# A change to a kernel

A Trainium2 kernel in Tile. Each change is traced through the code before it is run; then its result is given, and at the end why.

## The inputs

From the reference program:

~~~python
D_MODEL = 1024
BATCH = 1
SEQ = 512
DEPTH = 2
N_EVEN = (DEPTH + 1) // 2
N_ODD = DEPTH // 2
ATTN_HEADS = 4
QK_DIM = 64
V_DIM = 2 * QK_DIM
ATTN_WIDTH = ATTN_HEADS * V_DIM
Q_BLOCK = 128
LRU_WIDTH = D_MODEL // 2
LRU_HEADS = 4
LRU_HEAD_DIM = LRU_WIDTH // LRU_HEADS
CONV_WIDTH = 4
LRU_C = 8.0
LRU_MIN_RAD = 0.9
LRU_MAX_RAD = 0.999
Q_COLS = ATTN_HEADS * 2 * QK_DIM
K_COLS = ATTN_HEADS * 2 * QK_DIM
V_COLS = ATTN_WIDTH
IN_COLS = Q_COLS + K_COLS + V_COLS + 2 * LRU_WIDTH
MIX_WIDTH = ATTN_WIDTH + LRU_WIDTH
FOURIER_GROUPS = 4
FOURIER_GROUP_DIM = D_MODEL // FOURIER_GROUPS
D_FF = -(-8 * D_MODEL // (3 * 256)) * 256
EPS = 1e-6
kernel_name = 'hybrid_diffattn_rglru_fnet_encoder'
_drawn_inputs = setup_inputs
def setup_inputs(seed: int = 0) -> dict:
    key = jax.random.key(seed)
    ks = jax.random.split(key, 24)
    f32 = jnp.float32
    D = D_MODEL
    nrm = lambda k, shape, s: jax.random.normal(k, shape, f32) * s
    gain = lambda k, shape: 1.0 + 0.05 * jax.random.normal(k, shape, f32)
    rad2 = jax.random.uniform(ks[20], (N_EVEN, 2, LRU_WIDTH), f32,
                              LRU_MIN_RAD ** 2, LRU_MAX_RAD ** 2)
    a0 = jnp.sqrt(rad2)
    return {
        'x': jax.random.normal(ks[0], (BATCH, SEQ, D), f32),
        'ln_mix_pre': gain(ks[1], (DEPTH, D)),
        'ln_mix_post': gain(ks[2], (DEPTH, D)),
        'ln_ffn_pre': gain(ks[3], (DEPTH, D)),
        'ln_ffn_post': gain(ks[4], (DEPTH, D)),
        'w_in': nrm(ks[5], (N_EVEN, D, IN_COLS), D ** -0.5),
        'w_mix_out': nrm(ks[6], (N_EVEN, MIX_WIDTH, D), MIX_WIDTH ** -0.5),
        'lambda_q1': nrm(ks[7], (N_EVEN, QK_DIM), 0.1),
        'lambda_k1': nrm(ks[8], (N_EVEN, QK_DIM), 0.1),
        'lambda_q2': nrm(ks[9], (N_EVEN, QK_DIM), 0.1),
        'lambda_k2': nrm(ks[10], (N_EVEN, QK_DIM), 0.1),
        'attn_subln': gain(ks[11], (N_EVEN, V_DIM)),
        'conv_w': nrm(ks[12], (N_EVEN, CONV_WIDTH, LRU_WIDTH), CONV_WIDTH ** -0.5),
        'conv_b': nrm(ks[13], (N_EVEN, LRU_WIDTH), 0.01),
        'lru_w_a': nrm(ks[14], (N_EVEN, 2, LRU_HEADS, LRU_HEAD_DIM, LRU_HEAD_DIM), LRU_HEAD_DIM ** -0.5),
        'lru_b_a': nrm(ks[15], (N_EVEN, 2, LRU_WIDTH), 0.01),
        'lru_w_i': nrm(ks[16], (N_EVEN, 2, LRU_HEADS, LRU_HEAD_DIM, LRU_HEAD_DIM), LRU_HEAD_DIM ** -0.5),
        'lru_b_i': nrm(ks[17], (N_EVEN, 2, LRU_WIDTH), 0.01),
        'lru_lambda': jnp.log(a0) - jnp.log1p(-a0),
        'w_fourier_out': nrm(ks[18], (N_ODD, D, D), D ** -0.5),
        'w_ffn_gate': nrm(ks[19], (DEPTH, D, D_FF), D ** -0.5),
        'w_ffn_up': nrm(ks[21], (DEPTH, D, D_FF), D ** -0.5),
        'w_ffn_down': nrm(ks[22], (DEPTH, D_FF, D), D_FF ** -0.5),
    }
def setup_inputs(seed=0):
    import zlib
    import numpy as np
    out = dict(_drawn_inputs(seed))
    spreads = {}
    factors = {'lambda_q2': 5.371,
     'lambda_k2': 26.618,
     'lru_b_a': 51.938,
     'lru_b_i': 31.575,
     'lambda_q1': 64.0,
     'lambda_k1': 64.0}
    for name, (base, spread) in spreads.items():
        noise = np.random.default_rng([zlib.crc32(name.encode()), seed]).standard_normal(out[name].shape)
        drawn = base * np.exp(spread * noise) if base else spread * noise
        out[name] = __import__('jax').numpy.asarray(drawn.astype(out[name].dtype))
    for name, factor in factors.items():
        out[name] = (out[name] * factor).astype(out[name].dtype)
    return out
~~~

## The kernel

This version passes the check below.

~~~python
import math
from contextlib import ExitStack
import numpy as np
import concourse.bass as bass
import concourse.tile as tile
from concourse import mybir
from concourse._compat import with_exitstack
from concourse.masks import make_identity
F32 = mybir.dt.float32
F32R = mybir.dt.float32r
AF = mybir.ActivationFunctionType
ALU = mybir.AluOpType
AX = mybir.AxisListType
P = 128
D = 1024
S = 512
NT = S // P
KD = D // P
DFF = 2816
NF = DFF // P
HEADS = 4
QK = 64
EPS = 1e-6
LAM_INIT = 0.2
LRU_C = 8.0
NTILE = 33
NRAW = 3
LO_POOL = (8,9,10,11,12,13,48,50,52,54)
HI_DVE = (4,5,6)
@with_exitstack
def encoder_kernel(
    ctx: ExitStack,
    tc: tile.TileContext,
    x, ln_mix_pre, ln_mix_post, ln_ffn_pre, ln_ffn_post, w_in, w_mix_out,
    lambda_q1, lambda_k1, lambda_q2, lambda_k2, attn_subln, conv_w, conv_b,
    lru_w_a, lru_b_a, lru_w_i, lru_b_i, lru_lambda, w_fourier_out,
    w_ffn_gate, w_ffn_up, w_ffn_down, alibi, dft_pos, dft_ch,
    out,
):
    nc = tc.nc
    V, A, G, T = nc.vector, nc.scalar, nc.gpsimd, nc.tensor
    const = ctx.enter_context(tc.tile_pool(name="const", bufs=1))
    xpool = ctx.enter_context(tc.tile_pool(name="xpool", bufs=1))
    hpool = ctx.enter_context(tc.tile_pool(name="hpool", bufs=1))
    gpool = ctx.enter_context(tc.tile_pool(name="gpool", bufs=2))
    raws = ctx.enter_context(tc.tile_pool(name="raws", bufs=NRAW))
    tiles = ctx.enter_context(tc.tile_pool(name="tiles", bufs=NTILE))
    small = ctx.enter_context(tc.tile_pool(name="small", bufs=8))
    dram = ctx.enter_context(tc.tile_pool(name="dram", bufs=1, space=bass.MemoryType.DRAM))
    psum = ctx.enter_context(tc.tile_pool(name="psum", bufs=8, space=bass.MemoryType.PSUM))
    uid = [0]
    def nm(s):
        uid[0] += 1
        return f"{s}_{uid[0]}"
    def tile1k(name, dtype=F32):
        return tiles.tile([P, 1024], dtype, name=nm(name), tag="t")
    def pair(name, dtype=F32):
        t_ = tile1k(name, dtype)
        return t_[:, 0:S], t_[:, S:2 * S]
    def bank(name):
        return psum.tile([P, S], F32, name=nm(name), tag="ps")
    def sm(name, n=1):
        return small.tile([P, n], F32, name=nm(name), tag=f"sm{n}")
    def f(ap):
        return ap.bitcast(F32)
    def order_after(ins, others):
        for b in others:
            tc.add_manual_dep(
                ins.ins, b.ins.name,
                mybir.DependencyInfo(mybir.DependencyClass.NoSync, mybir.DependencyReason.DATA),
                reason="order",
            )
    sets = {"name": None, "prev": [], "cur": []}
    def act(out_, in_, func, name, **kw):
        ins = A.activation(out_, in_, func, **kw)
        if sets["name"] != name:
            sets.update(name=name, prev=sets["cur"], cur=[])
        order_after(ins, sets["prev"])
        sets["cur"].append(ins)
        return ins
    def split(hi, lo, src, hi_eng=A, lo_eng=V):
        if hi_eng is A:
            A.copy(hi, src)
        else:
            hi_eng.tensor_copy(hi, src)
        lo_eng.tensor_tensor(out=lo, in0=src, in1=f(hi), op=ALU.subtract)
    def mm3(ps, l, r, start, stop, **kw):
        T.matmul(ps, lhsT=l[0], rhs=r[0], start=start, stop=False, **kw)
        T.matmul(ps, lhsT=l[0], rhs=r[1], start=False, stop=False, **kw)
        T.matmul(ps, lhsT=l[1], rhs=r[0], start=False, stop=stop, **kw)
    def gbc(ap, l, name, eng=G, after=None):
        g = gpool.tile([P, D], F32, name=nm(name), tag="g")
        d = eng.dma_start(g, ap[l:l + 1, :].broadcast_to([P, D]))
        if after is not None:
            order_after(d, [after])
        return g
    xt = [xpool.tile([P, D], F32, name=f"x{t}", tag=f"x{t}") for t in range(NT)]
    def load_x(t, n=1):
        for i in range(n):
            sl = slice(i * D // n, (i + 1) * D // n)
            nc.sync.dma_start(xt[t][:, sl], x[t * P:(t + 1) * P, sl])
    load_x(0, 2)
    grow = tile1k("grow")[0:1, :]
    nc.scalar.dma_start(grow, ln_mix_pre[0:1, :])
    units = []
    def unit_cols(ap, c0):
        return ("c", ap[:, c0:c0 + 256].rearrange("(kt p) f -> p kt f", p=P))
    def unit_rows(ap, r0):
        return ("r", ap[r0:r0 + 256, :].rearrange("(kt p) f -> p kt f", p=P))
    for u in (4, 5, 6, 7, "lru", 0, 2, 1, 3, 8, 9):
        if u == "lru":
            units.append(("l", None))
        else:
            units.append(unit_cols(w_in, u * 256))
    for u in (0, 2, 3, 1):
        units.append(unit_rows(w_mix_out, u * 256))
    def ffn_units(l):
        for u in range(NF // 2):
            units.append(unit_cols(w_ffn_gate[l], u * 256))
            units.append(unit_cols(w_ffn_up[l], u * 256))
        for u in range(NF // 2):
            units.append(unit_rows(w_ffn_down[l], u * 256))
    ffn_units(0)
    wfold = dram.tile([D, D], F32, name="wfold")
    for u in range(4):
        units.append(unit_rows(wfold, u * 256))
    ffn_units(1)
    prepped = {}
    emitted = [0]
    consumed = [0]
    def prep_half():
        i = emitted[0]
        if i >= len(units):
            return
        kind, ap = units[i]
        halves = prepped.setdefault(i, [])
        h = len(halves)
        raw = raws.tile([P, 1024], F32, name=nm("raw"), tag="raw")
        if kind == "c":
            nc.sync.dma_start(raw.rearrange("p (k c) -> p k c", c=256), ap[:, 4 * h:4 * h + 4, :])
        elif kind == "r":
            nc.sync.dma_start(raw, ap[:, h, :])
        else:
            nc.sync.dma_start(raw.rearrange("p (dh j) -> p dh j", j=P),
                              (lru_w_a, lru_w_i)[h].rearrange("d h i j -> i (d h) j"))
        hi, lo = tile1k("whi", F32R), tile1k("wlo", F32R)
        split(hi, lo, raw, hi_eng=V if i in HI_DVE else A, lo_eng=G if i in LO_POOL else V)
        halves.append((hi, lo))
        if h:
            emitted[0] += 1
    rowx = {}
    def row_index(name, base, first):
        ix = const.tile([P, 1], mybir.dt.int32, name="ix" + name)
        G.iota(ix, pattern=[[0, 1]], base=base, channel_multiplier=-1)
        G.memset(ix[0:1, :], first)
        rowx[name] = bass.IndirectOffsetOnAxis(ap=ix, axis=0)
    def gather(tile_, rows_, ix):
        G.indirect_dma_start(out=tile_, out_offset=None, in_=rows_, in_offset=ix)
    def fold_w(g):
        a, b, c = (tile1k("fold") for _ in range(3))
        nc.sync.dma_start(a, w_fourier_out[g * 256:g * 256 + P, :])
        gather(b, w_fourier_out, rowx["w%d" % g])
        G.memset(b[0:1, :], 0.0)
        V.tensor_tensor(out=c, in0=a, in1=b, op=ALU.add)
        V.tensor_tensor(out=a, in0=a, in1=b, op=ALU.subtract)
        for z, w in enumerate((c, a)):
            G.dma_start(wfold[g * 256 + z * P:g * 256 + (z + 1) * P, :], w)
    def prep_one():
        prep_half()
        prep_half()
    last_unit = [len(units)]
    def next_unit(ahead=3):
        i = consumed[0]
        consumed[0] += 1
        while emitted[0] <= i + ahead and emitted[0] < last_unit[0]:
            prep_one()
        return prepped.pop(i)
    def wcol(unit, kt, c0, n):
        hi, lo = unit[kt // 4]
        o = (kt % 4) * 256 + c0
        return hi[:, o:o + n], lo[:, o:o + n]
    ident = const.tile([P, P], F32, name="ident")
    make_identity(nc, ident)
    junk = const.tile([P, S], F32, name="junk")
    for g in range(4):
        row_index("w%d" % g, g * 256 + 256, g * 256)
    row_index("c", 256, 0)
    row_index("d", P, P)
    row_index("oc", S, 256)
    row_index("od", 384, 384)
    mhalf = const.tile([P, 4], F32, name="mhalf")
    V.memset(mhalf, -0.5)
    RD = 1.0 / math.sqrt(D)
    def inv_rms(ssa, ssb):
        m0, m, r = sm("m"), sm("m"), sm("r")
        V.tensor_scalar(out=m0, in0=ssa, scalar1=EPS, scalar2=None, op0=ALU.add)
        V.tensor_tensor(out=m, in0=ssb, in1=m0, op=ALU.add)
        G.tensor_tensor(out=r, in0=m, in1=mhalf[:, 0:1], op=ALU.pow)
        return r
    def pre_stats(t, junk):
        ss = [sm("ss"), sm("ss")]
        for h in range(2):
            A.activation(junk[h], xt[t][:, h * S:(h + 1) * S], AF.Square, scale=RD, accum_out=ss[h])
        return inv_rms(ss[0], ss[1])
    hn = {}
    def new_hn():
        hn["hi"] = hpool.tile([P, KD, S], F32R, name=nm("hnhi"), tag="hnhi")
        hn["lo"] = hpool.tile([P, KD, S], F32R, name=nm("hnlo"), tag="hnlo")
    def hns(kt, c0=0, n=S):
        return hn["hi"][:, kt, c0:c0 + n], hn["lo"][:, kt, c0:c0 + n]
    xn = {}
    def pre_norm(t, g):
        xs_ = pair("xn")
        r = pre_stats(t, xs_)
        for h in range(2):
            sl = slice(h * S, (h + 1) * S)
            V.scalar_tensor_tensor(out=xs_[h], in0=xt[t][:, sl], scalar=r, in1=g[h] if isinstance(g, list) else g[:, sl], op0=ALU.mult, op1=ALU.mult)
        xn[t] = xs_
    def turn_x(t):
        for h, xh in enumerate(xn.pop(t)):
            pt = bank("pT")
            for k in range(4):
                T.transpose(pt[:, k * P:(k + 1) * P], xh[:, k * P:(k + 1) * P], ident)
            dst = slice(t * P, (t + 1) * P)
            pv = pt.rearrange("p (k c) -> p k c", c=P)
            split(hn["hi"][:, h * 4:h * 4 + 4, dst], hn["lo"][:, h * 4:h * 4 + 4, dst], pv)
    def post_norm(t, ps, g, eng=V):
        ys = pair("y")
        ss = [sm("ss"), sm("ss")]
        for h in range(2):
            eng.tensor_tensor(out=ys[h], in0=ps[h], in1=g[:, h * S:(h + 1) * S], op=ALU.mult)
            A.activation(junk, ps[h], AF.Square, scale=RD, accum_out=ss[h])
        r = inv_rms(ss[0], ss[1])
        for h in range(2):
            sl = slice(h * S, (h + 1) * S)
            V.scalar_tensor_tensor(out=xt[t][:, sl], in0=ys[h], scalar=r, in1=xt[t][:, sl], op0=ALU.mult, op1=ALU.add)
    def proj_tok(ks, lhs, chunk, tail, finish, late=None, hook=None, spare=False):
        ps = [[bank("pj"), bank("pj")] for _ in range(NT)]
        nk = len(ks)
        ws = {}
        ls = {}
        def part(t, h, i):
            if i not in ws:
                ws[i], ws[i + 1] = next_unit(3 if i + 2 < nk else 2)
            if i not in ls:
                ls[i] = lhs(ks[i])
            mm3(ps[t][h], [a[:, t * P:(t + 1) * P] for a in ls[i]],
                [b[:, h * S:(h + 1) * S] for b in ws[i]], i == 0, i == nk - 1)
        def chunks(ts):
            for i0 in range(0, nk - tail, chunk):
                for t in ts:
                    for i in range(i0, i0 + chunk):
                        for h in range(2):
                            part(t, h, i)
                        if hook:
                            hook()
        chunks(range(NT - spare))
        for t in range(NT):
            seq = [(h, i) for h in range(2) for i in range(nk - tail, nk)]
            if spare and t == 0:
                seq.sort(key=lambda hi: hi[1] == nk - 1)
            for n, (h, i) in enumerate(seq):
                part(t, h, i)
                if hook:
                    hook()
                if late and t >= 2 and n == tail - 1:
                    late(t - 2)
            finish(t, ps[t])
            if spare and t == 0:
                chunks([NT - 1])
        if late:
            deferred.extend((lambda: late(2), lambda: late(3)))
    deferred = []
    def col_tiles(unit_list, consume, halves, late=False):
        if halves:
            pss = [bank("pc") for _ in unit_list]
            for h in range(2):
                for (u, c), ps in zip(unit_list, pss):
                    for kt in range(KD):
                        mm3(ps[:, h * 256:(h + 1) * 256], wcol(u, kt, c, P), hns(kt, h * 256, 256), kt == 0, kt == KD - 1)
                    if deferred and (h == 1 or c == P) and not (late and h == 0):
                        deferred.pop(0)()
                while late and deferred:
                    deferred.pop(0)()
            for i, ps in enumerate(pss):
                consume(i, ps)
        else:
            for i, (u, c) in enumerate(unit_list):
                ps = bank("pc")
                for kt in range(KD):
                    mm3(ps, wcol(u, kt, c, P), hns(kt), kt == 0, kt == KD - 1)
                consume(i, ps)
    vs = []
    def v_part(t, j):
        if j == 0:
            vs.append(bank("pv"))
        ps = vs[t][:, j * 256:(j + 1) * 256]
        for kt in range(KD):
            mm3(ps, hns(kt, t * P, P), wcol(uv[j], kt, 0, 256), kt == 0, kt == KD - 1)
        if j:
            hl = pair("v", F32R)
            split(*hl, vs[t])
            vs[t] = hl
    zeros = tile1k("zeros", F32R)[:, 0:S]
    V.memset(f(zeros), 0.0)
    ones = const.tile([1, P], F32R, name="ones")
    V.memset(f(ones), 1.0)
    pz = bank("pz")
    for n in range(10):
        T.matmul(pz, lhsT=zeros[:, 0:P], rhs=zeros, start=True, stop=True)
    new_hn()
    grows = [tile1k("grow", F32R)[0:1, :] for n in range(2)]
    split(*grows, grow)
    g_pre0 = [bank("pg"), bank("pg")]
    for h in range(2):
        for n in range(2):
            T.matmul(g_pre0[h], lhsT=ones, rhs=grows[n][:, h * S:(h + 1) * S], start=n == 0, stop=n == 1)
    pre_norm(0, g_pre0)
    prep_half()
    load_x(1)
    turn_x(0)
    prep_half()
    load_x(2)
    pre_norm(1, g_pre0)
    load_x(3)
    uv = [next_unit(-1)]
    v_part(0, 0)
    turn_x(1)
    pre_norm(2, g_pre0)
    prep_half()
    v_part(1, 0)
    turn_x(2)
    pre_norm(3, g_pre0)
    prep_half()
    uv.append(next_unit(-1))
    v_part(2, 0)
    turn_x(3)
    v_part(0, 1)
    v_part(3, 0)
    prep_one()
    v_part(1, 1)
    vecs = {}
    row0 = 0
    vrows = const.tile([P, P], F32, name="vrows")
    V.memset(vrows, 0.0)
    for name, ap in (
        ("cw", conv_w[0].rearrange("k (c p) -> (k c) p", p=P)),
        ("cb", conv_b[0].rearrange("(c p) -> c p", p=P)),
        ("ba", lru_b_a[0].rearrange("d (c p) -> (d c) p", p=P)),
        ("bi", lru_b_i[0].rearrange("d (c p) -> (d c) p", p=P)),
        ("lamv", lru_lambda[0].rearrange("d (c p) -> (d c) p", p=P)),
        ("subg", attn_subln[0].rearrange("(c p) -> c p", p=P)),
    ):
        n = ap.shape[0]
        nc.sync.dma_start(vrows[row0:row0 + n, :], ap)
        vecs[name] = (row0, n)
        row0 += n
    lv = const.tile([P, 4, QK], F32, name="lv")
    for n, ap in enumerate((lambda_q1, lambda_k1, lambda_q2, lambda_k2)):
        nc.sync.dma_start(lv[:, n, :], ap[0:1, :].broadcast_to([P, QK]))
    uxr = [next_unit(1), next_unit(0)]
    xc, xcs = [None] * 4, [None] * 4
    vcols = const.tile([P, P], F32, name="vcols")
    cw, cb, ba, bi, lamv, subg = (vcols[:, r:r + n] for r, n in vecs.values())
    def turn_vecs():
        pvec = bank("pvec")
        T.transpose(pvec[:, 0:P], vrows, ident)
        V.tensor_copy(vcols, pvec[:, 0:P])
    xcp = [None] * 2
    def take_xr(c, ps):
        if c % 2 == 0:
            xcp[c // 2] = pair("xc")
        y = xcp[c // 2][c % 2]
        A.activation(y, ps, AF.Identity, bias=cb[:, c:c + 1], scale=cw[:, 8 + c:9 + c])
        for k, (o, i_) in ((0, (slice(2, S), slice(0, S - 2))), (1, (slice(1, S), slice(0, S - 1))), (3, (slice(0, S - 1), slice(1, S)))):
            V.scalar_tensor_tensor(out=y[:, o], in0=ps[:, i_], scalar=cw[:, k * 4 + c:k * 4 + c + 1], in1=y[:, o], op0=ALU.mult, op1=ALU.add)
        xc[c], xcs[c] = y, pair("xcs", F32R)
        split(*xcs[c], y)
    def make_xr(c):
        ps = bank("pxr")
        for kt in range(KD):
            mm3(ps, wcol(uxr[c // 2], kt, (c % 2) * P, P), hns(kt), kt == 0, kt == KD - 1)
        take_xr(c, ps)
    turn_vecs()
    make_xr(0)
    prep_one()
    make_xr(1)
    prep_one()
    lam2 = const.tile([P, 2], F32, name="lam2")
    lj = const.tile([P, QK], F32, name="lj")
    for m in range(2):
        V.tensor_tensor(out=lj, in0=lv[:, 2 * m, :], in1=lv[:, 2 * m + 1, :], op=ALU.mult)
        V.reduce_sum(out=lam2[:, m:m + 1], in_=lj, axis=AX.X)
    elam = const.tile([P, 2], F32, name="elam")
    act(elam, lam2, AF.Exp, "exp")
    nlam = const.tile([P, 1], F32, name="nlam")
    V.scalar_tensor_tensor(out=nlam, in0=elam[:, 0:1], scalar=LAM_INIT, in1=elam[:, 1:2], op0=ALU.add, op1=ALU.subtract)
    V.tensor_scalar(out=nlam, in0=nlam, scalar1=-1.0, scalar2=None, op0=ALU.mult)
    subg2 = const.tile([P, 1], F32, name="subg2")
    V.tensor_scalar(out=subg2, in0=subg, scalar1=1.0 - LAM_INIT, scalar2=None, op0=ALU.mult)
    n8 = [const.tile([P, 8], F32, name=f"n8_{i}") for i in range(6)]
    V.tensor_scalar(out=n8[0], in0=lamv, scalar1=-1.0, scalar2=None, op0=ALU.mult)
    V.tensor_tensor(out=n8[1], in0=lamv, in1=n8[0], op=ALU.max)
    act(n8[2], n8[1], AF.Exp, "exp", scale=-1.0)
    V.tensor_scalar(out=n8[3], in0=n8[2], scalar1=2.0, scalar2=None, op0=ALU.add)
    V.reciprocal(n8[3], n8[3])
    V.tensor_tensor(out=n8[3], in0=n8[2], in1=n8[3], op=ALU.mult)
    V.tensor_tensor(out=n8[4], in0=n8[3], in1=n8[3], op=ALU.mult)
    V.memset(n8[5], 2.0 / 19.0)
    for k in (17, 15, 13, 11, 9, 7, 5, 3, 1):
        V.tensor_tensor(out=n8[5], in0=n8[5], in1=n8[4], op=ALU.mult)
        V.tensor_scalar(out=n8[5], in0=n8[5], scalar1=2.0 / k, scalar2=None, op0=ALU.add)
    V.tensor_tensor(out=n8[5], in0=n8[5], in1=n8[3], op=ALU.mult)
    V.tensor_scalar(out=n8[0], in0=n8[0], scalar1=0.0, scalar2=None, op0=ALU.max)
    V.tensor_tensor(out=n8[5], in0=n8[5], in1=n8[0], op=ALU.add)
    cl = const.tile([P, 8], F32, name="cl")
    clh = const.tile([P, 8], F32, name="clh")
    V.tensor_scalar(out=cl, in0=n8[5], scalar1=-LRU_C, scalar2=None, op0=ALU.mult)
    V.tensor_scalar(out=clh, in0=cl, scalar1=0.5, scalar2=None, op0=ALU.mult)
    ulru = next_unit(0)
    gates = {}
    last_ix = [None]
    def make_gates(c):
        for d in range(2):
            g2 = pair("gate")
            for n, b_ in enumerate((ba, bi)):
                ps = bank("pg")
                o = (d * 4 + c) * P
                mm3(ps, [w[:, o:o + P] for w in ulru[n]], xcs[c], True, True)
                act(g2[n], ps, AF.Sigmoid, "sigmoid", bias=b_[:, d * 4 + c:d * 4 + c + 1])
            last_ix[0] = G.tensor_tensor(out=g2[1], in0=g2[1], in1=xc[c], op=ALU.mult)
            gates[d, c] = g2
    lru_ac = {}
    thp = {}
    def lru_decay(d, c):
        r, ix = gates[d, c]
        if d == 0:
            thp[c] = pair("th")
        j = d * 4 + c
        th = thp[c][d]
        act(th, r, AF.Tanh, "exp", scale=clh[:, j:j + 1])
        act(r, r, AF.Exp, "exp", scale=cl[:, j:j + 1])
        V.scalar_tensor_tensor(out=th, in0=r, scalar=1.0, in1=th, op0=ALU.add, op1=ALU.mult)
        V.tensor_scalar(out=r, in0=th, scalar1=1.0, scalar2=None, op0=ALU.add)
        V.scalar_tensor_tensor(out=th, in0=th, scalar=2.0, in1=th, op0=ALU.add, op1=ALU.mult)
        lru_ac[d, c] = (r, th, ix)
    hsum = [None] * 4
    def lru_root(d, c):
        a_, q, ix = lru_ac[d, c]
        act(q, q, AF.Sqrt, "sqrt", scale=-1.0)
        G.tensor_tensor(out=ix, in0=ix, in1=q, op=ALU.mult)
    def lru_scan(d, c):
        a_, q, u = lru_ac.pop((d, c))
        if d == 0:
            sc = V.tensor_tensor_scan(out=u, data0=a_, data1=u, initial=0.0, op0=ALU.mult, op1=ALU.add)
            hsum[c] = u
        else:
            sc = V.tensor_tensor_scan(out=u[:, ::-1], data0=a_[:, ::-1], data1=u[:, ::-1], initial=0.0, op0=ALU.mult, op1=ALU.add)
        order_after(sc, [last_score[0]])
        if d:
            G.tensor_tensor(out=hsum[c], in0=hsum[c], in1=u, op=ALU.add)
    qks = {}
    bias = {}
    halves = (slice(0, QK), slice(QK, 2 * QK))
    def proj_qk(h0):
        qh = {}
        for z in range(2):
            u = next_unit(1)
            for h in (h0, h0 + 1):
                if z == 0:
                    bias[h] = tile1k("bias")
                    G.dma_start(bias[h][:, 0:896], alibi[h])
                ps = bank("pqk")
                for kt in range(KD):
                    mm3(ps, wcol(u, kt, (h - h0) * P, P), hns(kt), kt == 0, kt == KD - 1)
                    if kt == KD // 2 - 1:
                        yield
                a = pair("qk", F32R)
                split(*a, ps)
                if z == 0:
                    qh[h] = a
                else:
                    qks[h] = (qh[h], a)
                yield
    probs = {}
    sums = {}
    last_score = [None]
    def scores(h, t):
        q_, k_ = qks[h]
        pr = pair("p")
        if t == 0:
            sums[h] = sm("sums", 8)
        s_ = sums[h]
        ps = [bank("psc"), bank("psc")]
        for n, (i, j) in enumerate(((0, 0), (0, 1), (1, 0))):
            for m, sl in enumerate(halves):
                T.matmul(ps[m], lhsT=q_[i][sl, t * P:(t + 1) * P], rhs=k_[j][sl, :], start=n == 0, stop=n == 2)
        for m in range(2):
            mn = sm("mn")
            last_score[0] = V.tensor_tensor_reduce(out=pr[m], in0=ps[m], in1=bias[h][:, 384 - t * P:384 - t * P + S],
                                   op0=ALU.add, op1=ALU.min, scale=-1.0 / math.sqrt(QK), scalar=3.0e38, accum_out=mn)
            act(pr[m], pr[m], AF.Exp, "exp", scale=-1.0, bias=mn, accum_out=s_[:, m * NT + t:m * NT + t + 1])
        c1 = sm("c1")
        V.reciprocal(c1, s_[:, NT + t:NT + t + 1])
        V.scalar_tensor_tensor(out=c1, in0=c1, scalar=nlam, in1=s_[:, t:t + 1], op0=ALU.mult, op1=ALU.mult)
        V.scalar_tensor_tensor(out=pr[0], in0=pr[1], scalar=c1, in1=pr[0], op0=ALU.mult, op1=ALU.add)
        probs[h, t] = pr[0]
    aT = {}
    def turn(h, t):
        a_ = probs.pop((h, t))
        if t % 2 == 0:
            aT[h] = [tile1k("aT", F32R).rearrange("p (k q) -> p k q", q=2 * P) for _ in range(2)]
        pT = bank("paT")
        for kt in range(4):
            T.transpose(pT[:, kt * P:(kt + 1) * P], a_[:, kt * P:(kt + 1) * P], ident)
        split(*[a[:, :, (t % 2) * P:(t % 2 + 1) * P] for a in aT[h]], pT.rearrange("p (k q) -> p k q", q=P))
    poT, oT, pos_, on = {}, {}, {}, {}
    def av(h, j):
        if j == 0:
            poT[h] = bank("poT")
        for kt in range(4):
            mm3(poT[h][:, j * 256:(j + 1) * 256], [b[:, h * P:(h + 1) * P] for b in vs[kt]], [a[:, kt, :] for a in aT[h]], kt == 0, kt == 3)
        if j == 1:
            oT[h] = pair("oT")
            A.copy(oT[h][0], poT[h])
    def norm_o(h):
        po = bank("po")
        for t in range(NT):
            T.transpose(po[:, t * P:(t + 1) * P], oT[h][0][:, t * P:(t + 1) * P], ident)
        o = oT[h][1]
        A.activation(o, po, AF.Square)
        m = sm("m4", 4)
        V.reduce_sum(out=m, in_=o.rearrange("p (t d) -> p t d", d=P), axis=AX.X)
        s2 = sm("s2", 4)
        V.scalar_tensor_tensor(out=s2, in0=sums[h][:, 0:NT], scalar=P * EPS, in1=sums[h][:, 0:NT], op0=ALU.mult, op1=ALU.mult)
        V.tensor_tensor(out=m, in0=m, in1=s2, op=ALU.add)
        V.tensor_scalar(out=m, in0=m, scalar1=1.0 / P, scalar2=None, op0=ALU.mult)
        r = sm("r4", 4)
        G.tensor_tensor(out=r, in0=m, in1=mhalf, op=ALU.pow)
        for t in range(NT):
            A.activation(o[:, t * P:(t + 1) * P], po[:, t * P:(t + 1) * P], AF.Copy, scale=r[:, t:t + 1])
        on[h] = o
    mixT = [None] * 8
    def turn_o(h):
        pT = bank("pmT")
        for t in range(NT):
            T.transpose(pT[:, t * P:(t + 1) * P], on[h][:, t * P:(t + 1) * P], ident)
        hi, lo = mixT[h] = pair("mx", F32R)
        A.activation(hi, pT, AF.Copy, scale=subg2)
        V.scalar_tensor_tensor(out=lo, in0=pT, scalar=subg2, in1=f(hi), op0=ALU.mult, op1=ALU.subtract)
    yg = [None] * 4
    ygp = [None] * 2
    def proj_yg():
        for c in range(4):
            if c % 2 == 0:
                u = next_unit(1)
                ygp[c // 2] = pair("yg")
            ps = bank("pyg")
            for kt in range(KD):
                mm3(ps, wcol(u, kt, (c % 2) * P, P), hns(kt), kt == 0, kt == KD - 1)
                if kt == KD // 2 - 1:
                    yield
            if c < 3:
                A.copy(ygp[c // 2][c % 2], ps)
                ps = ygp[c // 2][c % 2]
            yg[c] = ps
            yield
    def take_yg(c):
        y = ygp[c // 2][c % 2]
        act(y, yg[c], AF.Gelu_apprx_tanh, "gelu")
        V.tensor_tensor(out=y, in0=y, in1=hsum[c], op=ALU.mult)
        mixT[4 + c] = pair("mx", F32R)
        split(*mixT[4 + c], y)
    fill = proj_qk(0)
    make_xr(2)
    make_gates(0)
    make_xr(3)
    make_gates(1)
    v_part(2, 1)
    prep_one()
    make_gates(2)
    make_gates(3)
    lru = [(d, c) for c in range(4) for d in range(2)]
    for dc in lru:
        lru_decay(*dc)
    v_part(3, 1)
    for _ in fill:
        pass
    for dc in lru:
        lru_root(*dc)
    steps = [(h, t) for h in range(HEADS) for t in range(NT)]
    n = len(steps)
    def finish_step(i):
        def step(lag):
            return steps[i - lag] if 0 <= i - lag < n else (None, None)
        h, t = step(3)
        if h is not None and t % 2:
            av(h, t // 2)
        h, t = step(2)
        if h is not None:
            turn(h, t)
        h, t = step(4)
        if t == NT - 1:
            norm_o(h)
        h, t = step(6)
        if t == NT - 1:
            turn_o(h)
    scans = list(lru)
    for i in range(n):
        scores(*steps[i])
        if i % 8 == 0:
            fill = proj_qk(2) if i == 0 else proj_yg()
        next(fill)
        if i % 3 and scans:
            lru_scan(*scans.pop(0))
        finish_step(i)
        if i in (12,15):
            prep_one()
    last = HEADS - 1
    rest = {
        0: lambda: (av(last, 0), turn(last, NT - 2)),
        1: lambda: turn(last, NT - 1),
        3: lambda: turn_o(last - 1),
        4: lambda: av(last, 1),
        5: lambda: norm_o(last),
        15: lambda: turn_o(last),
        2: lambda: (take_yg(0), take_yg(1)),
        6: lambda: (take_yg(2), take_yg(3)),
    }
    count = [0]
    def drain():
        if count[0] in rest:
            rest[count[0]]()
        count[0] += 1
    def ffn(l, after, tail, hook=None, wide=False, early=None):
        gated = [None] * NF
        def consume(i, ps, u):
            fc = 2 * u + (i % 2)
            if i < 2:
                if i == 0:
                    gated[fc], gated[fc + 1] = pair("gated")
                act(gated[fc], ps, AF.Silu, "silu")
            else:
                V.tensor_tensor(out=gated[fc], in0=gated[fc], in1=ps, op=ALU.mult)
        if wide:
            ug, uu, vg = next_unit(2), next_unit(1), next_unit(0)
            col_tiles([(ug, 0), (ug, P), (uu, 0), (uu, P), (vg, 0), (vg, P)],
                      lambda i, ps: consume(i, ps, 0) if i < 4 else consume(i - 4, ps, 1), True, True)
            vu = next_unit(3)
            col_tiles([(vu, 0), (vu, P)], lambda i, ps: consume(i + 2, ps, 1), False)
        for u in range(2 if wide else 0, NF // 2):
            if early:
                early(u)
            ug = next_unit(3 if u else 1)
            uu = next_unit(3 if u else 0)
            col_tiles([(ug, 0), (ug, P), (uu, 0), (uu, P)], lambda i, ps, u=u: consume(i, ps, u), u == 0)
        g = gbc(ln_ffn_post, l, "gpost")
        def lhs(k):
            hl = pair("gs", F32R)
            split(*hl, gated[k])
            return hl
        def finish(t, ps):
            post_norm(t, ps, g)
            after(t)
        proj_tok(range(NF), lhs, 2, tail, finish, hook=hook)
    g_post0 = gbc(ln_mix_post, 0, "gpost", after=last_ix[0])
    g_fpre0 = gbc(ln_ffn_pre, 0, "gpre", after=last_ix[0])
    new_hn()
    def fin0(t, ps):
        post_norm(t, ps, g_post0)
        pre_norm(t, g_fpre0)
    proj_tok((0, 1, 4, 5, 6, 7, 2, 3), lambda k: mixT[k], 2, 6, fin0, turn_x, drain, True)
    hf = [None] * NT
    def pre_norm_tok(t):
        r = pre_stats(t, [junk, junk])
        h = tile1k("h")
        V.tensor_tensor(out=h, in0=xt[t], in1=g_pre1[0], op=ALU.mult)
        hv = h.rearrange("p (g c) -> p g c", c=256)
        w = tile1k("w")
        wv = w.rearrange("p (z g c) -> p z g c", g=4, c=P)
        V.tensor_copy(wv[:, :, :, 0:1].rearrange("p z g c -> p g (z c)"), hv[:, :, 0:256:P])
        V.tensor_tensor(out=wv[:, 0, :, 1:P], in0=hv[:, :, 1:P], in1=hv[:, :, 255:P:-1], op=ALU.add)
        V.tensor_tensor(out=wv[:, 1, :, 1:P], in0=hv[:, :, 1:P], in1=hv[:, :, 255:P:-1], op=ALU.subtract)
        hi = hn["hi"][:, 2 * t:2 * t + 2, :].rearrange("p a b -> p (a b)")
        lo = hn["lo"][:, 2 * t:2 * t + 2, :].rearrange("p a b -> p (a b)")
        for z in range(2):
            sl = slice(z * S, (z + 1) * S)
            A.activation(hi[:, sl], w[:, sl], AF.Copy, scale=r)
            V.scalar_tensor_tensor(out=lo[:, sl], in0=w[:, sl], scalar=r, in1=f(hi[:, sl]), op0=ALU.mult, op1=ALU.subtract)
        hf[t] = (hi, lo)
    g_pre1 = []
    scratch = dram.tile([2 * P, D], F32, name="scratch")
    def after0(t):
        if t == 0:
            new_hn()
        pre_norm_tok(t)
        if t >= 2:
            nc.sync.dma_start(scratch[(t - 2) * P:(t - 1) * P, :], xt[t])
    chT = []
    def chw(i):
        return chT[i // 8][:, (i % 8) * P:(i % 8 + 1) * P]
    def load_ch():
        chT.extend(tile1k("ch", F32R) for _ in range(2))
        for z in range(2):
            for n in range(2):
                G.dma_start(chw(2 * z + n), dft_ch[n, :, z * 256:z * 256 + P])
        G.memset(f(chT[0][:, S:]), 0.0)
        G.memset(f(chT[1]), 0.0)
        for g in range(4):
            G.dma_start(chw(4 + g)[32 * g:32 * g + 1, :], dft_ch[0, 0:1, 512:512 + P])
            for q in range(3):
                G.dma_start(chw(8 + g)[:, 32 * q + g:32 * q + g + 1], dft_ch[0, :, P:P + 1])
            G.memset(f(chw(12)[32 * g:32 * g + 1, g:g + 65:32]), 1.0 / 16.0)
        G.memset(f(chw(13)[:, 0:1]), 1.0)
    posT = []
    calls = [0]
    def load_dft():
        calls[0] += 1
        if calls[0] == 8:
            load_ch()
        if calls[0] == 24:
            g_pre1.append(gbc(ln_mix_pre, 1, "gpre"))
        k = len(posT)
        if k < 4 and calls[0] >= 32 + 4 * k:
            posT.append([])
            for z in range(2):
                w = tile1k("pos", F32R)
                G.dma_start(w[:, 0:257], dft_pos[z, k * P:(k + 1) * P, 0:257])
                G.dma_start(w[:, 258:513], dft_pos[z, k * P:(k + 1) * P, 257:512])
                G.memset(f(w[:, 257:258]), 0.0)
                q = sm("q", 2)
                ends = f(w[:, 0:257:256])
                G.tensor_scalar(out=q, in0=ends, scalar1=0.5, scalar2=None, op0=ALU.mult)
                G.tensor_tensor(out=w[:, 0:1], in0=q[:, 0:1], in1=q[:, 1:2], op=ALU.add)
                G.tensor_tensor(out=w[:, 256:257], in0=q[:, 1:2], in1=q[:, 0:1], op=ALU.subtract)
                posT[k].append(w)
    last_unit[0] = len(units) - 4 - NF // 2 * 3
    ffn(0, after0, 6, load_dft, early=lambda u: fold_w(u - 1) if 0 < u < 5 else None)
    last_unit[0] = len(units)
    prep_one()
    xr = [xt[0], xpool.tile([P, D], F32, name=nm("x2"), tag="x2"), xpool.tile([P, D], F32, name=nm("x3"), tag="x3"), xt[1]]
    ups = {}
    def pos_dft(g, ts):
        if g not in ups:
            ups[g] = bank("put")
        ps = ups[g]
        for t in ts:
            for z, (r0, o0, n) in enumerate(((0, 0, 258), (257, 256, 256))):
                o = (z * 4 + g) * P
                mm3(ps[:, o0:o0 + n], [a[:, o:o + P] for a in hf[t]], [a[:, r0:r0 + n] for a in posT[t]],
                    t == 0 and z == 0, t == 3 and z == 1, skip_group_check=True)
    def pos_rest(ts):
        if "r" not in ups:
            ups["r"] = bank("put")
        ps = ups["r"]
        for t in ts:
            mm3(ps[:, 0:258], [a[:, S:2 * S:4] for a in hf[t]],
                [a[:, 0:258] for a in posT[t]], t == 0, t == 3)
    uts = {}
    def take_u(g):
        uts[g] = pair("u", F32R)
        split(*uts[g], ups[g])
    w128 = tile1k("w128")
    G.memset(w128, 0.0)
    for q in range(3):
        nc.sync.dma_start(w128[32 * q:32 * q + 4, :], w_fourier_out.rearrange("(g j) d -> g j d", j=256)[:, P, :])
    wr = tile1k("wr", F32R)
    A.copy(wr, w128)
    V.tensor_tensor(out=wr[32:64, :], in0=w128[32:64, :], in1=f(wr[32:64, :]), op=ALU.subtract)
    fr = tile1k("fr", F32R)
    for g in range(4):
        pos_dft(g, (0, 1, 2))
    pos_rest((0, 1, 2))
    prep_one()
    pos_rest((3,))
    uts["r"] = pair("u", F32R)
    split(*[a[:, 0:258] for a in uts["r"]], ups["r"][:, 0:258])
    for g in range(4):
        pos_dft(g, (3,))
        take_u(g)
    fe, fo, e256 = [None] * 4, [None] * 4, {}
    def ch_dft(g):
        pe, po = bank("pe"), bank("po")
        ut, ur = uts[g], uts["r"]
        mm3(pe[:, 0:258], (chw(0), chw(1)), [a[:, 0:258] for a in ut], True, False)
        for a in ur:
            T.matmul(pe[:, 0:258], lhsT=chw(4 + g), rhs=a[:, 0:258], start=False, stop=a is ur[1])
        mm3(po[:, 0:256], (chw(2), chw(3)), [a[:, 256:512] for a in ut], True, True)
        eo = tile1k("feo", F32R).rearrange("p (n k) -> p n k", k=256)
        e, o = fe[g], fo[g] = (eo[:, 0, :], eo[:, 1, :]), (eo[:, 2, :], eo[:, 3, :])
        split(*[a[:, 0:256] for a in e], pe[:, 0:256])
        e256[g] = sm("e256")
        V.tensor_copy(e256[g], pe[:, 256:257])
        for a in o:
            G.memset(f(a[:, 0:1]), 0.0)
        split(*[a[:, 1:256] for a in o], po[:, 1:256])
    def ch_rest():
        ps = bank("pe")
        n = 0
        for g in (0, 1, 2, 3, "r"):
            for a in uts[g]:
                T.matmul(ps[:, 0:258], lhsT=chw(8 + (4 if g == "r" else g)), rhs=a[:, 0:258], start=n == 0, stop=n == 9)
                n += 1
        e256["r"] = sm("e256")
        V.tensor_copy(e256["r"], ps[:, 256:257])
        A.copy(fr[:, 0:256], ps[:, 0:256])
        V.tensor_tensor(out=fr[64:P, 0:256], in0=ps[64:P, 0:256], in1=f(fr[64:P, 0:256]), op=ALU.subtract)
    for g in range(4):
        ch_dft(g)
    ch_rest()
    gather(xr[1], scratch, rowx["c"])
    gather(xr[2], scratch, rowx["d"])
    g_post1 = gbc(ln_mix_post, 1, "gpost")
    g_fpre1 = gbc(ln_ffn_pre, 1, "gpre")
    new_hn()
    xt[:] = xr
    acc = tile1k("acc")
    for g in range(4):
        raw = raws.tile([P, 1024], F32, name=nm("raw"), tag="raw")
        nc.sync.dma_start(raw, wfold[g * 256:g * 256 + P, :])
        if g:
            V.scalar_tensor_tensor(out=acc, in0=raw, scalar=e256[g], in1=acc, op0=ALU.mult, op1=ALU.add)
        else:
            V.tensor_scalar(out=acc, in0=raw, scalar1=e256[0], scalar2=None, op0=ALU.mult)
    V.scalar_tensor_tensor(out=acc[0:32, :], in0=w128[0:32, :], scalar=e256["r"][0:32, :], in1=acc[0:32, :], op0=ALU.mult, op1=ALU.add)
    acch, accl = tile1k("acc", F32R), tile1k("acc", F32R)
    split(acch, accl, acc)
    psm = [[[bank("pm"), bank("pm")] for _ in range(2)] for _ in range(2)]
    def map_part(i, h, g):
        sl = slice(i * P, (i + 1) * P)
        d = slice(h * S, (h + 1) * S)
        ps = psm[i]
        mm3(ps[0][h], [a[:, sl] for a in fe[g]], [a[:, d] for a in wf[g][0]], g == 0, False)
        mm3(ps[1][h], [a[:, sl] for a in fo[g]], [a[:, d] for a in wf[g][1]], g == 0, g == 3 and i == 1)
    def map_rest(i, h):
        sl = slice(i * P, (i + 1) * P)
        d = slice(h * S, (h + 1) * S)
        T.matmul(psm[i][0][h], lhsT=fr[:, sl], rhs=wr[:, d], start=False, stop=True)
        if i == 0:
            for a in (acch, accl):
                T.matmul(psm[i][1][h], lhsT=chw(13), rhs=a[:, d], start=False, stop=a is accl)
    def map_out(i):
        y = [pair("ya"), pair("yc")]
        for h in range(2):
            A.copy(y[0][h], psm[i][1][h])
            V.tensor_tensor(out=y[1][h], in0=psm[i][0][h], in1=y[0][h], op=ALU.add)
            V.tensor_tensor(out=y[0][h], in0=psm[i][0][h], in1=y[0][h], op=ALU.subtract)
        for z in range(2):
            t = (z, 3 - z)[i]
            post_norm(t, y[z], g_post1, G if z else V)
            pre_norm(t, g_fpre1)
    wf = [next_unit(2)]
    for i in range(2):
        for h in range(2):
            map_part(i, h, 0)
    wf += [next_unit(2), next_unit(2), next_unit(2)]
    for h in range(2):
        for g in (1, 2, 3):
            map_part(0, h, g)
        map_rest(0, h)
    map_out(0)
    for g in (1, 2, 3):
        for h in range(2):
            map_part(1, h, g)
    for h in range(2):
        map_rest(1, h)
    turn_x(0)
    turn_x(1)
    map_out(1)
    deferred.extend((lambda: turn_x(2), lambda: turn_x(3)))
    def after1(t):
        if t in (1, 2):
            G.indirect_dma_start(out=out, out_offset=rowx[("oc", "od")[t - 1]], in_=xt[t], in_offset=None)
            return
        r = t // 3 * P
        for h, q in enumerate((nc.sync, A)):
            q.dma_start(out[r:r + P, h * S:(h + 1) * S], xt[t][:, h * S:(h + 1) * S])
    ffn(1, after1, 4, wide=True)
_INS = ['x', 'ln_mix_pre', 'ln_mix_post', 'ln_ffn_pre', 'ln_ffn_post', 'w_in', 'w_mix_out',
        'lambda_q1', 'lambda_k1', 'lambda_q2', 'lambda_k2', 'attn_subln', 'conv_w', 'conv_b',
        'lru_w_a', 'lru_b_a', 'lru_w_i', 'lru_b_i', 'lru_lambda', 'w_fourier_out',
        'w_ffn_gate', 'w_ffn_up', 'w_ffn_down']
_SQUEEZE = {'x', 'w_in', 'w_mix_out', 'lru_w_a', 'lru_w_i', 'w_fourier_out'}
def _parts(a):
    def r12(v):
        m, e = np.frexp(v)
        return np.ldexp(np.rint(m * 4096.0) / 4096.0, e)
    hi = r12(a)
    lo = r12(a - hi)
    return np.stack([hi, lo]).astype(np.float32)
def _constants():
    p = np.arange(P)[:, None]
    u = np.arange(896)[None, :]
    slopes = 2.0 ** (-8.0 * np.arange(1, HEADS + 1) / HEADS)
    alibi = (-math.sqrt(QK) * slopes[:, None, None] * np.abs(p - (u - 384))).astype(np.float32)
    s = np.arange(S)
    ang = 2.0 * np.pi * ((s[:, None] * s[None, :]) % S) / S
    pos = np.empty((S, S))
    pos[:, :256] = np.cos(ang[:, :256])
    pos[:, 256] = np.cos(ang[:, 256])
    pos[:, 257:] = np.sin(ang[:, 1:256])
    pos /= math.sqrt(S)
    c = np.arange(256)
    angc = 2.0 * np.pi * ((c[:, None] * c[None, :]) % 256) / 256
    chm = np.stack([np.cos(angc), np.sin(angc)]) / 16.0
    chm = chm.reshape(2, 2, P, 256).transpose(2, 1, 0, 3).reshape(P, 1024)
    return {'alibi': alibi, 'dft_pos': _parts(pos), 'dft_ch': _parts(chm)}
def kernel(**inputs):
    import concourse.bacc as _bacc
    import concourse.tile as _tile
    from concourse.bass_utils import run_bass_kernel_spmd as _run
    nc = _bacc.Bacc("TRN2", target_bir_lowering=False, num_devices=1)
    arrays, args = {}, []
    given = {}
    for name in _INS:
        a = np.ascontiguousarray(inputs[name])
        if name in _SQUEEZE:
            a = a.reshape(a.shape[1:])
        given[name] = a
    given.update(_constants())
    for name, a in given.items():
        arrays[f"in_{name}_dram"] = a
        args.append(nc.dram_tensor(f"in_{name}_dram", a.shape, mybir.dt.from_np(a.dtype), kind="ExternalInput").ap())
    args.append(nc.dram_tensor("out_0_dram", (S, D), F32, kind="ExternalOutput").ap())
    with _tile.TileContext(nc) as tc:
        encoder_kernel(tc, *args)
    r = _run(nc, [arrays], core_ids=[0])
    return r.results[0]["out_0_dram"].reshape(1, S, D)
~~~

## The check

Each version is built for the chip and then run in the instruction-level simulator with its race detector on. The run must end, and the outputs must be finite and agree with the reference within bounds. A version can fail by a data race, a semaphore race, a deadlock, NaN or inf, wrong values, a read of memory that it has not written, or a refusal by the build. The simulator fills memory that was never written with NaN and refuses most reads of bytes that still belong to an earlier tile. Tile gives a tile its slot at its first write; tiles of one tag take their slots in the order in which the code first writes them, while other ready work may be reordered; a deadlock over slots is found when the kernel is built.

## Change 1, to the kernel above

~~~diff
--- before.py
+++ after.py
@@ -25,7 +25,7 @@
 LRU_C = 8.0
 NTILE = 33
 NRAW = 3
-LO_POOL = (8,9,10,11,12,13,48,50,52,54)
+LO_POOL = (48, 49)
 HI_DVE = (4,5,6)
 @with_exitstack
 def encoder_kernel(
@@ -224,11 +224,11 @@
             dst = slice(t * P, (t + 1) * P)
             pv = pt.rearrange("p (k c) -> p k c", c=P)
             split(hn["hi"][:, h * 4:h * 4 + 4, dst], hn["lo"][:, h * 4:h * 4 + 4, dst], pv)
-    def post_norm(t, ps, g, eng=V):
+    def post_norm(t, ps, g):
         ys = pair("y")
         ss = [sm("ss"), sm("ss")]
         for h in range(2):
-            eng.tensor_tensor(out=ys[h], in0=ps[h], in1=g[:, h * S:(h + 1) * S], op=ALU.mult)
+            V.tensor_tensor(out=ys[h], in0=ps[h], in1=g[:, h * S:(h + 1) * S], op=ALU.mult)
             A.activation(junk, ps[h], AF.Square, scale=RD, accum_out=ss[h])
         r = inv_rms(ss[0], ss[1])
         for h in range(2):
@@ -712,12 +712,23 @@
                 G.dma_start(chw(8 + g)[:, 32 * q + g:32 * q + g + 1], dft_ch[0, :, P:P + 1])
             G.memset(f(chw(12)[32 * g:32 * g + 1, g:g + 65:32]), 1.0 / 16.0)
         G.memset(f(chw(13)[:, 0:1]), 1.0)
+    last_row = []
+    def load_last():
+        w128, wr = tile1k("w128"), tile1k("wr", F32R)
+        G.memset(w128, 0.0)
+        for q in range(3):
+            nc.sync.dma_start(w128[32 * q:32 * q + 4, :], w_fourier_out.rearrange("(g j) d -> g j d", j=256)[:, P, :])
+        A.copy(wr, w128)
+        V.tensor_tensor(out=wr[32:64, :], in0=w128[32:64, :], in1=f(wr[32:64, :]), op=ALU.subtract)
+        last_row.extend((w128, wr))
     posT = []
     calls = [0]
     def load_dft():
         calls[0] += 1
         if calls[0] == 8:
             load_ch()
+        if calls[0] == 12:
+            load_last()
         if calls[0] == 24:
             g_pre1.append(gbc(ln_mix_pre, 1, "gpre"))
         k = len(posT)
@@ -738,7 +749,7 @@
     ffn(0, after0, 6, load_dft, early=lambda u: fold_w(u - 1) if 0 < u < 5 else None)
     last_unit[0] = len(units)
     prep_one()
-    xr = [xt[0], xpool.tile([P, D], F32, name=nm("x2"), tag="x2"), xpool.tile([P, D], F32, name=nm("x3"), tag="x3"), xt[1]]
+    xr = [xt[1], xpool.tile([P, D], F32, name=nm("x2"), tag="x2"), xpool.tile([P, D], F32, name=nm("x3"), tag="x3"), xt[0]]
     ups = {}
     def pos_dft(g, ts):
         if g not in ups:
@@ -760,24 +771,20 @@
     def take_u(g):
         uts[g] = pair("u", F32R)
         split(*uts[g], ups[g])
-    w128 = tile1k("w128")
-    G.memset(w128, 0.0)
-    for q in range(3):
-        nc.sync.dma_start(w128[32 * q:32 * q + 4, :], w_fourier_out.rearrange("(g j) d -> g j d", j=256)[:, P, :])
-    wr = tile1k("wr", F32R)
-    A.copy(wr, w128)
-    V.tensor_tensor(out=wr[32:64, :], in0=w128[32:64, :], in1=f(wr[32:64, :]), op=ALU.subtract)
-    fr = tile1k("fr", F32R)
     for g in range(4):
         pos_dft(g, (0, 1, 2))
     pos_rest((0, 1, 2))
-    prep_one()
     pos_rest((3,))
     uts["r"] = pair("u", F32R)
     split(*[a[:, 0:258] for a in uts["r"]], ups["r"][:, 0:258])
     for g in range(4):
         pos_dft(g, (3,))
         take_u(g)
+    prep_one()
+    w128, wr = last_row
+    feo = hpool.tile([P, 16, 256], F32R, name=nm("feo"), tag="hnhi")
+    rows_ = hpool.tile([P, 4, D], F32R, name=nm("rows"), tag="hnlo")
+    acch, accl, fr = rows_[:, 0, :], rows_[:, 1, :], rows_[:, 2, 0:256]
     fe, fo, e256 = [None] * 4, [None] * 4, {}
     def ch_dft(g):
         pe, po = bank("pe"), bank("po")
@@ -786,9 +793,9 @@
         for a in ur:
             T.matmul(pe[:, 0:258], lhsT=chw(4 + g), rhs=a[:, 0:258], start=False, stop=a is ur[1])
         mm3(po[:, 0:256], (chw(2), chw(3)), [a[:, 256:512] for a in ut], True, True)
-        eo = tile1k("feo", F32R).rearrange("p (n k) -> p n k", k=256)
+        eo = feo[:, 4 * g:4 * g + 4, :]
         e, o = fe[g], fo[g] = (eo[:, 0, :], eo[:, 1, :]), (eo[:, 2, :], eo[:, 3, :])
-        split(*[a[:, 0:256] for a in e], pe[:, 0:256])
+        split(*e, pe[:, 0:256])
         e256[g] = sm("e256")
         V.tensor_copy(e256[g], pe[:, 256:257])
         for a in o:
@@ -808,12 +815,14 @@
     for g in range(4):
         ch_dft(g)
     ch_rest()
-    gather(xr[1], scratch, rowx["c"])
-    gather(xr[2], scratch, rowx["d"])
+    gather(xr[1], scratch, rowx["d"])
+    gather(xr[2], scratch, rowx["c"])
     g_post1 = gbc(ln_mix_post, 1, "gpost")
     g_fpre1 = gbc(ln_ffn_pre, 1, "gpre")
-    new_hn()
     xt[:] = xr
+    prep_one()
+    prep_one()
+    wf = [next_unit(-1) for g in range(4)]
     acc = tile1k("acc")
     for g in range(4):
         raw = raws.tile([P, 1024], F32, name=nm("raw"), tag="raw")
@@ -823,7 +832,6 @@
         else:
             V.tensor_scalar(out=acc, in0=raw, scalar1=e256[0], scalar2=None, op0=ALU.mult)
     V.scalar_tensor_tensor(out=acc[0:32, :], in0=w128[0:32, :], scalar=e256["r"][0:32, :], in1=acc[0:32, :], op0=ALU.mult, op1=ALU.add)
-    acch, accl = tile1k("acc", F32R), tile1k("acc", F32R)
     split(acch, accl, acc)
     psm = [[[bank("pm"), bank("pm")] for _ in range(2)] for _ in range(2)]
     def map_part(i, h, g):
@@ -845,34 +853,28 @@
             A.copy(y[0][h], psm[i][1][h])
             V.tensor_tensor(out=y[1][h], in0=psm[i][0][h], in1=y[0][h], op=ALU.add)
             V.tensor_tensor(out=y[0][h], in0=psm[i][0][h], in1=y[0][h], op=ALU.subtract)
-        for z in range(2):
-            t = (z, 3 - z)[i]
-            post_norm(t, y[z], g_post1, G if z else V)
+        for z in (0, 1) if i else (1, 0):
+            t = (3 - z, z)[i]
+            post_norm(t, y[z], g_post1)
             pre_norm(t, g_fpre1)
-    wf = [next_unit(2)]
-    for i in range(2):
+    for i in (1, 0):
+        for g in range(4):
+            for h in range(2):
+                map_part(i, h, g)
         for h in range(2):
-            map_part(i, h, 0)
-    wf += [next_unit(2), next_unit(2), next_unit(2)]
-    for h in range(2):
-        for g in (1, 2, 3):
-            map_part(0, h, g)
-        map_rest(0, h)
-    map_out(0)
-    for g in (1, 2, 3):
-        for h in range(2):
-            map_part(1, h, g)
-    for h in range(2):
-        map_rest(1, h)
-    turn_x(0)
-    turn_x(1)
-    map_out(1)
+            map_rest(i, h)
+        prep_one()
+        if i == 0:
+            new_hn()
+            turn_x(0)
+            turn_x(1)
+        map_out(i)
     deferred.extend((lambda: turn_x(2), lambda: turn_x(3)))
     def after1(t):
         if t in (1, 2):
-            G.indirect_dma_start(out=out, out_offset=rowx[("oc", "od")[t - 1]], in_=xt[t], in_offset=None)
+            G.indirect_dma_start(out=out, out_offset=rowx[("od", "oc")[t - 1]], in_=xt[t], in_offset=None)
             return
-        r = t // 3 * P
+        r = (P, None, None, 0)[t]
         for h, q in enumerate((nc.sync, A)):
             q.dma_start(out[r:r + P, h * S:(h + 1) * S], xt[t][:, h * S:(h + 1) * S])
     ffn(1, after1, 4, wide=True)
~~~

### Trace

1. The hunks, in order.
   - `LO_POOL = (48, 49)`: which units' low parts are subtracted on G instead of V.
   - `post_norm` loses `eng`; the product always runs on V.
   - `load_last()` is new, called at hook call 12: `w128` and `wr` (tag "t") are now written during `ffn(0)`.
   - `xr` becomes `[xt[1], x2, x3, xt[0]]`.
   - The old `w128`/`wr`/`fr` block goes and one `prep_one()` moves. `feo` (tag "hnhi") and `rows_` (tag "hnlo") are new, holding fe/fo and `acch`, `accl`, `fr`.
   - `ch_dft` takes views of `feo`.
   - The gathers swap indices. `new_hn()` moves late. Two `prep_one()` and four `next_unit(-1)` precede `acc`.
   - `map_out` changes its t mapping; the map loop runs i=1 then i=0.
   - `after1` changes its output rows.

2. Units. There are 11 + 4 = 15 (0..14), ffn 0 has 22 column units (15..36) and 11 row units (37..47), wfold has 48..51, ffn 1 has 52..84. So 48 and 49 are wfold units. Their low part is G subtracting `f(hi)` from `raw`, all SBUF, which GpSimd may access. The removed entries go to V with the same arithmetic.

3. Does unit consumption stay aligned? `ffn(0)` runs with `last_unit` = 85 - 4 - 33 = 48, so emitted = consumed = 48 at its end. Then `prep_one()` gives 48, the one after `take_u` 49, and the next two 50 and 51. `next_unit(-1)` for i = 48..51 tests `emitted <= i - 1` with emitted 52, emits nothing and pops four complete units. The map loop preps 52 and 53. In `ffn(1)`, `next_unit(2)` at i=52 preps 54; i=53 and i=54 find theirs present. `wf[g]` is consumed in the right order.

4. Do the row mappings agree? `row_index` gives base - p with entry 0 replaced. Scratch rows 0..255 hold tokens 256..511. Index "d" reads scratch 128 - p, with 128 at p=0: tokens 384 - p. Index "c" reads 256 - p with 0 first: token 256, then 511..385.
   - i=1: `t = (3 - z, z)[1] = z`. z=0 gives t=0, `xr[0]` = old `xt[1]` = tokens 128..255, with y[0]. z=1 gives t=1, the "d" tokens, with y[1].
   - i=0: `t = 3 - z`. z=1 gives t=2, the "c" tokens; z=0 gives t=3, tokens 0..127.
   
   Before the change, i=0 paired y[0] with tokens 0..127 and y[1] with "c", and i=1 paired y[0] with 128..255 and y[1] with "d". The pairing is the same. Output: t=1 uses "od" (384 - p), t=2 uses "oc" (512 - p, 256 first), t=0 writes from row P, t=3 from row 0. All 512 rows are written once. The swap is consistent.

5. Are the x2 and x3 tags safe? The gathers write the new tiles after the old `xt[2]`, `xt[3]` were last read by `after0` (the scratch DMA and `pre_norm_tok`). Those readers stand earlier in the code, and Tile orders both the tiles and the DRAM tile `scratch`.

6. Do "hnhi"/"hnlo" with one buffer deadlock or expose old data? The old `hn` tiles are `hf`, last read by `pos_dft(g, (3,))`. `feo` is first written in `ch_dft(0)`, and `rows_` in `ch_rest` through `A.copy(fr[:, 0:256], ...)`: both later. Sizes are 16·256·4 = 16384 bytes and 4·1024·4 = 16384, equal to 8·512·4. The next `hn` tiles are first written by `turn_x(0)`, which stands after the i=0 maps and both `map_rest(0, h)`, the last readers of `feo`, `fr`, `acch` and `accl`. No cycle.

7. Is every byte of these written before its read? In `feo`, group g takes planes 4g..4g+3. e planes are filled whole by `split(*e, pe[:, 0:256])`; o planes get `[0:1]` from the memset and `[1:256]` from the split. `fr` is 256 columns wide, and `map_rest` reads `sl` up to 256. `acch`, `accl` are planes 0 and 1, written by `split(acch, accl, acc)` before the maps. Plane 3 is neither written nor read.

8. `load_last`: is `w128` complete before use? G memsets, three DMAs fill rows 32q..32q+3, A copies, V subtracts on `[32:64]` for both SBUF inputs, one quadrant. `last_row` is filled because hook calls total 32 + 48 = 80, past 12. The outer `w128, wr = last_row` binds before `map_rest` runs. Local names inside the function do not collide.

9. Slots of "t", 33. The two extra tiles now live through the tail of `ffn(0)`. At call 12 (i0=4): gated 8, gs 2, weights 16, ch 2, last 2 = 30. At i0=6 before its splits: gated 8 + weights 16 + 4 = 28, then gs 2 while one gated tile leaves. At i0=14, call 32: gated 3, gs 2, weights 16, ch 2, last 2, pos 2 = 27. Tail: units 45..47 are 12, gs 6, ch 2, last 2, and pos reaches 8 at call 44: 30. That is the last hook call of t=0. `finish(0)` then needs `y`, 31, which is released before `h` and `w`, 32. So the peak is 32 of 33. It is tight, but each request waits only on readers that stand earlier.

10. Later slots. After `ffn(0)`: 12, unit 48 makes 16, `uts` 5 makes 21. pos leaves, unit 49 gives 17. Through 50 and 51: chT[1], `w128`, `wr` and 16 weights, 19, plus `acc` 20. In `map_out(1)`: 22 plus two y, one ys and two xn, 27. It fits. `raws` has three slots, each freed by its own split or acc step. "sm1" holds five `e256` until `acc`, before any norm needs more.

11. PSUM. psm[1] takes four banks, psm[0] four. The four banks of `turn_x(0)` and `turn_x(1)` need psm[1] released by `map_out(1)`, which stands before them. psm[1][1] stops at g=3; psm[0][1] stops at `accl` in `map_rest(0, h)`, and `chT[1]` is still alive. Every psm group has its own bank, so no `first_mm` of one clears another psm group's bits, as the Trainium skill's PSUM page warns. V in `map_out` has one PSUM input. G no longer enters `post_norm` products.

12. Order of `turn_x`. `xn[0]` and `xn[1]` come from `map_out(1)`, first in the loop. `xn[2]` and `xn[3]` come from `map_out(0)`, before the deferred calls. The first half columns in `col_tiles` are tiles 0 and 1, as needed. `gpool` has two slots: g_post1 and g_fpre1 follow the last reads of ffn 0's pair.

13. Weighing. No fault was found. The riskiest new access is the longer life of `w128` and `wr` in `ffn(0)`, closed by the count of 32 against `NTILE = 33`. Next is reuse of "hnhi", closed by `new_hn()` standing after the i=0 maps. The forecast is a pass, with leftover doubt in the one spare slot.

Verdict before the run: it passes the check (chance of passing: 87 in 100).

### Result

The version deadlocked.

~~~text
DeadlockException: Deadlock detected!
Tile gpost_852_5190 (needed by I-5191, InstDMACopy from kernel.py::93) is waiting for a slot of tag 'g' of pool 'gpool' (bufs=2); all of that tag's slots are held by gpost_658_3994, gpre_695_4239.
Tile gs_742_4515 (needed by I-4516, InstTensorCopy from kernel.py::83) is waiting for a slot of tag 't' of pool 'tiles' (bufs=33); all of that tag's slots are held by ch_675_4070, ch_676_4071, gated_586_3398, gated_603_3527, gated_620_3656, gated_637_3785, gated_654_3914, pos_704_4307, pos_706_4315, pos_716_4365, pos_718_4373, pos_720_4405, pos_722_4413, pos_732_4463, pos_734_4471, w128_685_4141, whi_697_4243, whi_700_4249, whi_709_4325, whi_712_4331, whi_725_4423, whi_728_4429, whi_737_4505, whi_740_4511, wlo_698_4244, wlo_701_4250, wlo_710_4326, wlo_713_4332, wlo_726_4424, wlo_729_4430, wlo_ [cut]
Tile raw_815_4947 (needed by I-4948, InstDMACopy from kernel.py::142) is waiting for a slot of tag 'raw' of pool 'raws' (bufs=3); all of that tag's slots are held by raw_744_4569, raw_747_4575, raw_812_4941.
If the tiles on a line above must be live at the same time, raise bufs= for their tag or give some of them another tag.
  line 927, in kernel: with _tile.TileContext(nc) as tc:
~~~

## Trying a fix

Step 9 counts hook calls wrongly: in `chunks`, `hook()` stands inside `for i`, giving 8 calls per chunk, not 4. Calls 32, 36, 40 and 44 therefore fall in i0=6, 8, 8 and 10. At i0=12, where `gs_742_4515` waits for tag 't', the live tiles are 5 gated, 2 ch, 8 pos and 16 weights, 31, plus `w128_685_4141` and, likely in the cut part, `wr`: 33. The two gs tiles make 35 against 33, and `gated_586_3398` leaves only after both. The lines on 'g' and 'raw' concern later requests and follow from this. The `calls[0] == 12` line set it off. The repair must keep both tiles out of the chunks. Other pools already take about 200 KiB per partition with `tiles`, so a later call is safer than raising `NTILE`; the tail has room.

~~~diff
--- before.py
+++ after.py
@@ -728,5 +728,5 @@
         if calls[0] == 8:
             load_ch()
-        if calls[0] == 12:
+        if calls[0] == 72:
             load_last()
         if calls[0] == 24:
~~~

Call 72 falls in the tail of t=0, after all six gs tiles are written and the last gated tile is free. Live are 12 weights, 6 gs, 2 ch and 8 pos, 28; `w128` and `wr` make 30. Then `y`, `h` and `w` reach 33 even if none is released. The hook runs 64 + 48 = 112 times, so `last_row` is filled. Up to call 72 the slots are as in the passing kernel. Left over is a fault hidden in the reordered map part. Chance of passing: 86 in 100.

The patched version passed the check.

The pass confirms that moving `load_last()` to call 72 clears the deadlock and that no second fault followed; the patched version was not run on a chip. It cures the fault, giving up the earlier start of these loads, by 60 calls. "must keep both tiles out of the chunks" is too strong: by the count, calls 58 to 64, in i0=14, also reach only 33. The count of 33 in the tail holds for t=0; later `y` tiles reuse slots.

## Why change 1 failed

That a tile holds its slot until its last reader has finished is inferred from the message. `w128` and `wr` are read again after `ffn(0)`, so a chunk that needs all 33 slots cannot wait for them. Before the change they were first written after `ffn(0)`. The fullest chunk then held 31 tiles, and its two `gs` tiles brought it to exactly 33, with nothing to spare.

On a chip. The build stops while the instructions are being ordered, so no program exists and nothing reaches a chip.

The trace in hindsight. Step 9 went wrong on "At i0=14, call 32: ... pos 2" and "32 of 33": it assumed one hook call per `t` and chunk, where a chunk makes 2·4 = 8. Call 12 is in i0=2, not i0=4, and the last hook call of t=0 is call 76, not call 44.

Step 8 repeats the error: the hook total is 64 + 48 = 112, not 80. Its conclusion that `last_row` is filled still holds, also in the patched version. Step 13 named the longer life of `w128` and `wr` as the riskiest access but closed it with the false count.

To carry over. When a change lengthens the life of tiles in a nearly full tag, place each counted hook call in its loop trip by indentation, then add up the live tiles at every chunk and in the tail, including the tiles the next split still needs.
